# A change to a kernel

A Trainium2 kernel in Tile. Each change is traced through the code before it is run; then its result is given, and at the end why.

## The inputs

From the reference program:

~~~python
D_MODEL = 2048
BATCH = 1
SEQ = 512
DEPTH = 1
CHUNK = 64
D_MIX = D_MODEL
ATTN_WIDTH = D_MIX // 2
SSD_WIDTH = D_MIX - ATTN_WIDTH
ATTN_HEAD_DIM = 128
ATTN_Q_HEADS = ATTN_WIDTH // ATTN_HEAD_DIM
ATTN_KV_HEADS = 2
ROPE_THETA = 500000.0
ROPE_PARTIAL_DIV = 4
IDX_HEADS = 16
IDX_HEAD_DIM = 64
IDX_TOPK_MAX = 256
Q_BLOCK = 128
SSD_HEAD_DIM = 64
SSD_HEADS = SSD_WIDTH // SSD_HEAD_DIM
SSD_GROUPS = 4
SSD_HEADS_PER_GROUP = SSD_HEADS // SSD_GROUPS
SSD_STATE = 128
SSD_CONV = 4
SSD_CHUNK = CHUNK
SSD_XBC_WIDTH = SSD_WIDTH + 2 * SSD_GROUPS * SSD_STATE
DEEPNORM_ALPHA = (2.0 * DEPTH) ** 0.25
DEEPNORM_BETA = (8.0 * DEPTH) ** -0.25
LN_EPS = 1e-5
RMS_EPS = 1e-5
IN_WIDTHS = (
    ATTN_Q_HEADS * ATTN_HEAD_DIM,
    ATTN_KV_HEADS * ATTN_HEAD_DIM,
    ATTN_KV_HEADS * ATTN_HEAD_DIM,
    ATTN_WIDTH,
    IDX_HEADS * IDX_HEAD_DIM,
    IDX_HEAD_DIM,
    IDX_HEADS,
    SSD_WIDTH,
    SSD_XBC_WIDTH,
    SSD_HEADS,
)
IN_TOTAL = sum(IN_WIDTHS)
VALUE_COL = 2
def setup_inputs(seed=0):
    out = dict(first_inputs(seed))
    for name, value in second_inputs(seed + 1).items():
        if name != "x":
            out[name + "_2"] = value
    return out
def setup_inputs(seed=0):
    import zlib
    import numpy as np
    out = dict(_drawn_inputs(seed))
    spreads = {}
    factors = {'conv_b': 7.585,
     'ln_b': 3.834,
     'norm1_g_2': 5.291,
     'gm_norm_g_2': 8.0,
     'gm_bs_2': 4.269,
     'q_norm_g_2': 8.0,
     'k_norm_g_2': 8.0,
     'out_norm_g_2': 6.091,
     'norm2_g_2': 4.954,
     'b_group_2': 8.0,
     'b_route_2': 8.0}
    for name, (base, spread) in spreads.items():
        noise = np.random.default_rng([zlib.crc32(name.encode()), seed]).standard_normal(out[name].shape)
        drawn = base * np.exp(spread * noise) if base else spread * noise
        out[name] = __import__('jax').numpy.asarray(drawn.astype(out[name].dtype))
    for name, factor in factors.items():
        out[name] = (out[name] * factor).astype(out[name].dtype)
    return out
~~~

## The kernel

This version passes the check below. Parts that the changes do not touch are left out, as marked.

~~~python
import numpy as np
import concourse.bacc as bacc
import concourse.bass as bass
import concourse.bass_isa as bass_isa
import concourse.tile as tile
from concourse import mybir
from concourse.bass_utils import run_bass_kernel_spmd
F32 = mybir.dt.float32
F32R = mybir.dt.float32r
BF16 = mybir.dt.bfloat16
I32 = mybir.dt.int32
AF = mybir.ActivationFunctionType
OP = mybir.AluOpType
AX = mybir.AxisListType
PSUM = bass.MemoryType.PSUM
DRAM = bass.MemoryType.DRAM
S, D = 512, 2048
KT = 16
# ... lines 19 to 23 left out
class Kern:
# ... lines 25 to 29 left out
    def split(self, src, tag, shape=None, lo_eng=None, pool=None):
        nc, p = self.nc, pool or self.strm
        shape = shape or list(src.shape)
        hi = p.tile(shape, F32R, tag=tag + 'h', name=tag + 'h')
        lo = p.tile(shape, F32R, tag=tag + 'l', name=tag + 'l')
        self.split_into(hi, lo, src, lo_eng)
        return hi, lo
    def split_into(self, hi, lo, src, lo_eng=None):
        nc = self.nc
        nc.scalar.copy(hi, src)
        (lo_eng or nc.vector).tensor_tensor(lo, src, hi.bitcast(F32), OP.subtract)
    def wchunk(self, src, n=512):
        raw = self.strm.tile([128, 2, n], F32, tag='raw', name='raw', bufs=4)
        self.nc.sync.dma_start(raw, src)
        self.nlo = getattr(self, 'nlo', 0) + 1
        return self.split(raw, 'w', lo_eng=self.nc.gpsimd if self.nlo % 2 else None)
# ... lines 46 to 52 left out
    def sps(self):
        return self.pss.tile([128, 512], F32, tag='s', name='s')
    def t_part(self, ps, w, op, kc, first, last):
        for j, pj in enumerate(ps):
            for kk in range(2):
                c = slice(j * 128, j * 128 + 128)
                self.mm3(pj, (w[0][:, kk, c], w[1][:, kk, c]),
                         (op[kc][0][:, kk, :], op[kc][1][:, kk, :]),
                         first and kk == 0, last and kk == 1)
    def r_part(self, ps, w, op, kc, first, last, cols=slice(0, 512), toks=range(4)):
        for j in toks:
            for kk in range(2):
                t = slice(j * 128, j * 128 + 128)
# ... lines 66 to 77 stand in the diff
        y = self.small.tile([128, n], F32, tag='rs_y%d' % n, name='rs_y')
        t = self.small.tile([128, n], F32, tag='rs_t%d' % n, name='rs_t')
        yi = y.bitcast(I32)
        nc.vector.tensor_scalar(yi, m.bitcast(I32), 1, None, OP.logical_shift_right)
        nc.vector.tensor_scalar(yi, yi, -1, 0x5f3759df, OP.mult, OP.add)
        for _ in range(3):
            nc.vector.tensor_tensor(t, y, y, OP.mult)
            nc.vector.scalar_tensor_tensor(t, t, -0.5, m, OP.mult, OP.mult)
            nc.vector.scalar_tensor_tensor(y, t, 1.5, y, OP.add, OP.mult)
        return y
    def transposes(self, out, ins):
        for i, x in enumerate(ins):
            self.nc.tensor.transpose(out[:, i * 128:(i + 1) * 128], x, self.ident)
    def build(self):
        tc, nc, a = self.tc, self.nc, self.a
        with tc.tile_pool(name='const', bufs=1) as self.const, \
                tc.tile_pool(name='small', bufs=2) as self.small, \
                tc.tile_pool(name='strm', bufs=3) as self.strm, \
                tc.tile_pool(name='dram', bufs=1, space=DRAM) as self.dram, \
# ... lines 97 to 105 stand in the diff
                self.xr_cm = tc.tile_pool(name='xr', bufs=1, side='right', reuse_waits='tile')
                self.xr = self.xr_cm.__enter__()
                self.phase_b()
            if self.stop != 'x1':
                with tc.tile_pool(name='mx', bufs=1, reuse_waits='tile') as self.mx:
                    self.gather()
                    self.m0_cm.__exit__(None, None, None)
                    self.experts()
            self.xr_cm.__exit__(None, None, None)
    def constants(self):
        nc, a = self.nc, self.a
        self.cst = self.const.tile([128, a['cst'].shape[1]], F32, name='cst')
        nc.sync.dma_start(self.cst, a['cst'])
        self.ident = self.cst[:, 0:128]
        self.mask_le = self.cst[:, 128:256]
        self.mask_lt = self.cst[:, 256:384]
# ... lines 122 to 152 stand in the diff
        kw = dict(bufs=1, side='right', reuse_waits='tile')
        op = []
        ps_small = self.sps()
        ps0 = [self.gps() for _ in range(4)]
        for kc in range(8):
            raw = self.strm.tile([128, 2, 512], F32, tag='raw', name='raw', bufs=4)
            nc.sync.dma_start(raw, a['xT'][kc])
            o = self.op_tiles(kc)
            self.split_into(o[0], o[1], raw)
            op.append(o)
            w = self.wchunk(a['w_small'][kc], 128)
            self.t_part([ps_small], w, op, kc, kc == 0, kc == 7)
            w = self.wchunk(a['w_in'][0, kc])
            self.t_part(ps0, w, op, kc, kc == 0, kc == 7)
        self.opx = op
        vec = pa.tile([128, a['vec_a'].shape[1]], F32, name='vec_a')
        nc.sync.dma_start(vec, a['vec_a'])
        self.convw = vec[:, 0:80].rearrange('p (t k) -> p t k', k=5)
        self.normw = vec[:, 80:88]
        self.hv = pa.tile([16, 2], F32, name='hv')
        nc.sync.dma_start(self.hv, a['head_vec'])
# ... lines 174 to 180 stand in the diff
            nc.sync.dma_start(tabq, a['tab_q'])
            mask = [at.tile([128, 128 * (i + 1)], F32, name='mask%d' % i) for i in range(4)]
            nc.vector.memset(mask[0], 0.0)
            nc.vector.memset(mask[0][0:64, 64:128], NEG)
            kT = [at.tile([128, 512], F32, name='kT%d' % j) for j in range(2)]
            vh = at.tile([128, 4, 256], F32R, name='vh')
            vl = at.tile([128, 4, 256], F32R, name='vl')
            with tc.tile_pool(name='ix', **kw) as ix:
                self.small_block(ix, ps_small)
# ... lines 190 to 202 stand in the diff
                    for i in range(4):
                        self.attend(a2, g, i, qT, kT[g], vh, vl, mask[i], oT[g])
        z = []
        for b in range(2):
            ps = self.gemm('R', a['w_in'][5 + b], op)
# ... lines 208 to 230 stand in the diff
            for c in range(8):
                o = self.op_tiles(c)
                src = self.mixs[:, 2 * c:2 * c + 2, :] if c < 4 else oT[c // 2 - 2][:, (c % 2) * 2:(c % 2) * 2 + 2, :]
# ... lines 234 to 239 stand in the diff
        for kc in range(8):
            w = self.wchunk(self.a['w_in'][2, kc])
            self.t_part(ps[0:2], (w[0][:, :, 0:256], w[1][:, :, 0:256]), op, kc, kc == 0, kc == 7)
            for j in range(4):
                for kk in range(2):
                    t = slice(j * 128, j * 128 + 128)
                    o = ps[2 + j // 2][:, (j % 2) * 256:(j % 2) * 256 + 256]
                    self.mm3(o, (op[kc][0][:, kk, t], op[kc][1][:, kk, t]),
                             (w[0][:, kk, 256:512], w[1][:, kk, 256:512]),
                             kc == 0 and kk == 0 and j % 2 == 0, kc == 7 and kk == 1 and j % 2 == 1)
        for j in range(2):
            nc.scalar.copy(kT[j], ps[j])
# ... lines 252 to 261 left out
    def small_block(self, ix, ps):
        nc = self.nc
        self.kidx = ix.tile([64, 512], F32, name='kidx')
        nc.scalar.copy(self.kidx, ps[0:64])
        nc.scalar.copy(self.dt, ps[64:80])
        w = ix.tile([16, 512], F32, name='widx')
        nc.scalar.activation(w, ps[96:112], AF.Copy, scale=1.0 / 32.0)
        pt = self.sps()
        for i in range(4):
            nc.tensor.transpose(pt[:, i * 16:(i + 1) * 16], w[:, i * 128:(i + 1) * 128], self.ident[0:16, 0:16])
        self.wrow = self.pa.tile([128, 4, 16], F32, name='wrow')
        nc.scalar.copy(self.wrow, pt[:, 0:64].rearrange('p (i h) -> p i h', h=16))
    def dt_block(self, tmp):
        nc, pa, hv, dt = self.nc, self.pa, self.hv, self.dt
# ... lines 276 to 280 left out
        nc.scalar.activation(e, e, AF.Exp, scale=-1.0)
# ... lines 282 to 294 left out
        an = pa.tile([16, 1], F32, name='an')
# ... lines 296 to 305 left out
        self.ac_d = self.dram.tile([16, 512], F32, name='ac_d')
        nc.sync.dma_start(self.ac_d, ac)
        pt = self.sps()
# ... lines 309 to 311 left out
            nc.tensor.transpose(pt[:, 64 + i * 16:64 + (i + 1) * 16], ac[:, sl], self.ident[0:16, 0:16])
        self.dtr = pa.tile([128, 4, 16], F32, name='dtr')
        self.acr = pa.tile([128, 4, 16], F32, name='acr')
        nc.scalar.copy(self.dtr, pt[:, 0:64].rearrange('p (i h) -> p i h', h=16))
        nc.scalar.copy(self.acr, pt[:, 64:128].rearrange('p (i h) -> p i h', h=16))
        self.eac = pa.tile([128, 4, 16], F32, name='eac')
        nc.scalar.activation(self.eac, self.acr, AF.Exp)
        self.D('dtr', self.dtr)
        self.D('acr', self.acr)
    def conv_block(self, g, ps):
# ... lines 322 to 333 stand in the diff
                                               acc[:, d:], OP.mult, OP.add)
            nc.scalar.activation(u, acc, AF.Silu)
            out.append(u)
        return out
    def ssd_group(self, g, xbc, z):
        nc, p = self.nc, self.ssd
        hs = slice(g * 4, g * 4 + 4)
        bT, cT = xbc[2], xbc[3]
        xs = p.tile([128, 4, 256], F32, name='xs')
        for j in range(2):
            pt = self.sps()
            self.transposes(pt, [xbc[j][:, c * 128:(c + 1) * 128] for c in range(4)])
            nc.scalar.copy(xs[:, :, j * 128:(j + 1) * 128], pt.rearrange('p (c f) -> p c f', c=4))
        br = p.tile([128, 4, 128], F32, name='br')
        pt = self.sps()
        self.transposes(pt, [bT[:, c * 128:(c + 1) * 128] for c in range(4)])
        nc.scalar.copy(br, pt.rearrange('p (c f) -> p c f', c=4))
# ... lines 351 to 355 left out
        nc.vector.tensor_tensor(dec, alast, self.acr[:, :, hs], OP.subtract)
# ... lines 357 to 359 left out
        nc.vector.tensor_tensor(m, m, acs.to_broadcast([128, 4, 4, 128]), OP.subtract)
# ... lines 361 to 363 left out
        pc = self.sps()
        for c in range(4):
            sl = slice(c * 128, (c + 1) * 128)
            nc.tensor.matmul(pc[:, sl], lhsT=bT[:, sl], rhs=cT[:, sl], start=True, stop=True)
        nc.vector.tensor_tensor(cb, pc.rearrange('p (c l) -> p c l', c=4),
                                self.mask_le[:, None, :].to_broadcast([128, 4, 128]), OP.mult)
        for h in range(4):
            nc.vector.tensor_tensor(m[:, h], m[:, h], cb, OP.mult)
        x4 = xs.rearrange('p c (h d) -> p c h d', h=4)
        xdt = p.tile([128, 4, 4, 64], F32, name='xdt')
        nc.vector.tensor_tensor(xdt, x4, self.dtr[:, :, hs][:, :, :, None].to_broadcast([128, 4, 4, 64]), OP.mult)
# ... lines 375 to 381 stand in the diff
                c = cc * 2 + c2
                for h in range(4):
                    o = c2 * 256 + h * 64
                    nc.tensor.matmul(py[:, o:o + 64], lhsT=m[:, h, c, :], rhs=xdt[:, c, h, :], start=True, stop=True)
            nc.vector.tensor_tensor(y[:, cc * 2:cc * 2 + 2, :], py.rearrange('p (c f) -> p c f', c=2),
                                    xs[:, cc * 2:cc * 2 + 2, :], OP.add)
        hst = None
        for c in range(3):
            pst = self.sps()
            nc.tensor.matmul(pst[:, 0:256], lhsT=br[:, c, :], rhs=xdd[:, c].rearrange('p h d -> p (h d)'), start=True, stop=True)
            hn = p.tile([128, 4, 64], F32, tag='hst', name='hst', bufs=2)
            st = pst[:, 0:256].rearrange('p (h d) -> p h d', h=4)
            if hst is None:
                nc.scalar.copy(hn, st)
            else:
                nc.vector.tensor_tensor(hn, hst, cdec[:, c, :, None].to_broadcast([128, 4, 64]), OP.mult)
                nc.vector.tensor_tensor(hn, hn, st, OP.add)
            hst = hn
            nc.tensor.matmul(pst[:, 256:512], lhsT=cT[:, (c + 1) * 128:(c + 2) * 128], rhs=hst.rearrange('p h d -> p (h d)'),
                             start=True, stop=True)
            yo = p.tile([128, 4, 64], F32, tag='yo', name='yo', bufs=2)
            nc.vector.tensor_tensor(yo, pst[:, 256:512].rearrange('p (h d) -> p h d', h=4),
                                    self.eac[:, c + 1, hs][:, :, None].to_broadcast([128, 4, 64]), OP.mult)
            nc.vector.tensor_tensor(y[:, c + 1, :], y[:, c + 1, :], yo.rearrange('p h d -> p (h d)'), OP.add)
# ... lines 406 to 412 stand in the diff
        r = self.rsqrt(ss, 4)
        for c in range(4):
            nc.vector.tensor_scalar(y[:, c, :], y[:, c, :], r[:, c:c + 1], None, OP.mult)
        for j in range(2):
            pt = self.sps()
            self.transposes(pt, [y[:, c, j * 128:(j + 1) * 128] for c in range(4)])
            k = g * 2 + j
            nc.scalar.activation(self.mixs[:, k, :], pt, AF.Copy, scale=self.normw[:, k:k + 1])
    def op_tiles(self, c):
        return (self.op.tile([128, 2, 512], F32R, name='oph%d' % c, tag='oph%d' % c),
                self.op.tile([128, 2, 512], F32R, name='opl%d' % c, tag='opl%d' % c))
    def indexer(self, ix, score, ps):
# ... lines 425 to 431 left out
        for p in (0, 64):
            nc.scalar.copy(khh[p:p + 64], k)
            nc.vector.tensor_tensor(kll[p:p + 64], k, khh[0:64].bitcast(F32), OP.subtract)
        for b in range(2):
            if b == 1:
                ps = self.gemm('T', a['w_in'][1], op)
            for j in range(4):
                q = ix.tile([128, 512], F32, tag='qi', name='qi', bufs=4)
                nc.scalar.copy(q, ps[j])
                self.rope(q, tab, SHUF_I, 128, ix)
                for half in range(2):
# ... lines 443 to 445 left out
                    nc.scalar.copy(st[me], q[me])
                    nc.vector.tensor_tensor(st[ot], q[me], st[me].bitcast(F32), OP.subtract)
                    for i in (1, 2, 3):
                        n = 128 * (i + 1)
                        pl = self.sps()
# ... lines 451 to 461 left out
    def topk(self, at, score):
        nc = self.nc
        for i in (1, 2, 3):
            for _ in range(16):
# ... lines 466 to 471 left out
    def attend(self, a2, g, i, qT, kT, vh, vl, mask, oT):
# ... lines 473 to 475 left out
        ps = []
        for h in range(4):
            sp = self.sps()
# ... lines 479 to 487 left out
            ps.append(p)
        po = self.sps()
        for kb in range(i + 1):
            pt = self.sps()
            self.transposes(pt, [p[:, kb * 128:(kb + 1) * 128] for p in ps])
            t = self.split(pt, 'pT', pool=a2)
            d = slice(g * 128, g * 128 + 128)
            self.mm3(po, (vh[:, kb, d], vl[:, kb, d]), t, kb == 0, kb == i)
        nc.scalar.copy(oT[:, :, ts], po.rearrange('p (h f) -> p h f', h=4))
    def row_bcast(self, pool, src, n, name):
        t = pool.tile([128, n], F32, name=name)
        self.nc.sync.dma_start(t, src.broadcast_to([128, n]))
        return t
    def rows_to_op(self, x, ops, i):
        nc = self.nc
        for b in range(len(ops) // 2):
            pt = self.sps()
            self.transposes(pt, [x[:, (4 * b + j) * 128:(4 * b + j + 1) * 128] for j in range(4)])
            for u in range(2):
                src = pt[:, u * 256:(u + 1) * 256].rearrange('p (k t) -> p k t', k=2)
                o = ops[2 * b + u]
                ts = slice(i * 128, i * 128 + 128)
                self.split_into(o[0][:, :, ts], o[1][:, :, ts], src)
    def phase_b(self):
# ... lines 512 to 518 stand in the diff
            lnb = self.row_bcast(ln, a['ln_b'], 2048, 'lnb')
            g1 = self.row_bcast(ln, a['norm1_g'], 2048, 'g1')
            s1 = self.row_bcast(ln, self.mod[:, 2048:4096], 2048, 's1')
            nc.vector.scalar_tensor_tensor(g1, s1, 1.0, g1, OP.add, OP.mult)
            nc.sync.dma_start(s1, self.mod[:, 0:2048].broadcast_to([128, 2048]))
# ... lines 524 to 530 stand in the diff
                    nc.vector.bn_stats(st[:, i, b, :], r[:, i, c])
            oph = [self.op_tiles(c) for c in range(8)]
            for i in range(4):
                mv = ln.tile([128, 2], F32, tag='mv', name='mv', bufs=2)
                nc.vector.bn_aggr(mv, st[:, i].rearrange('p b s -> p (b s)'))
                nc.vector.tensor_scalar(mv[:, 1:2], mv[:, 1:2], 1e-5, None, OP.add)
                rs = self.rsqrt(mv[:, 1:2], 1)
                t = ln.tile([128, 2048], F32, tag='t', name='t', bufs=2)
                nc.vector.scalar_tensor_tensor(t, r[:, i, :], mv[:, 0:1], lng, OP.subtract, OP.mult)
                nc.vector.scalar_tensor_tensor(r[:, i, :], t, rs, lnb, OP.mult, OP.add)
                ss = ln.tile([128, 1], F32, tag='ss', name='ss', bufs=2)
# ... lines 542 to 550 left out
        with tc.tile_pool(name='b2', **kw) as b2:
            self.mixer2(b2, oph)
        self.m0_cm = tc.tile_pool(name='m0', **kw)
        self.m0 = self.m0_cm.__enter__()
        self.route()
        self.D('x2', r)
    def head_norm(self, pool, x, g, out, scale=1.0 / 128, eps=1e-6):
        nc = self.nc
        ss = pool.tile([128, 4], F32, tag='hn_ss', name='hn_ss', bufs=2)
        jk = pool.tile([128, 128], F32, tag='hn_jk', name='hn_jk')
        for h in range(4):
            nc.scalar.activation(jk, x[:, h * 128:(h + 1) * 128], AF.Square, accum_out=ss[:, h:h + 1])
        nc.vector.tensor_scalar(ss, ss, scale, eps, OP.mult, OP.add)
        rs = self.rsqrt(ss, 4)
        for h in range(4):
            c = slice(h * 128, h * 128 + 128)
            nc.vector.scalar_tensor_tensor(out[:, c], x[:, c], rs[:, h:h + 1], g[h], OP.mult, OP.mult)
    def mixer2(self, b2, op):
        tc, nc, a, r = self.tc, self.nc, self.a, self.r
# ... lines 570 to 580 stand in the diff
        tri = b2.tile([128, 128], F32R, name='tri')
        nc.vector.tensor_scalar(one, self.ident, 0.0, 1.0, OP.mult, OP.add)
        nc.vector.tensor_scalar(tri, self.mask_lt, -1.0, 1.0, OP.mult, OP.add)
        neg = b2.tile([128, 128], F32, name='neg')
        nc.vector.tensor_scalar(neg, self.mask_lt, -NEG, NEG, OP.mult, OP.add)
        o = b2.tile([128, 4, 512], F32, name='o2')
        with tc.tile_pool(name='sb', **kw) as sb:
            qk = []
            for b, g in ((0, gq), (1, gk)):
                ps = self.gemm('R', a['w_in_2'][b], op)
                xT = sb.tile([128, 4, 512], F32, name='qkT%d' % b)
                for i in range(4):
                    t = b2.tile([128, 512], F32, tag='row', name='row', bufs=3)
                    self.head_norm(b2, ps[i], [g] * 4, t)
                    pt = self.sps()
                    self.transposes(pt, [t[:, h * 128:(h + 1) * 128] for h in range(4)])
                    nc.scalar.copy(xT[:, :, i * 128:(i + 1) * 128], pt.rearrange('p (h t) -> p h t', h=4))
                qk.append(xT)
            ps = self.gemm('R', a['w_in_2'][2], op)
            v = sb.tile([128, 4, 512], F32, name='v2')
            for i in range(4):
                nc.scalar.copy(v[:, i, :], ps[i])
            for h in range(4):
# ... lines 604 to 609 stand in the diff
                t = b2.tile([128, 512], F32, tag='row', name='row', bufs=3)
                vn = b2.tile([128, 512], F32, tag='row', name='vn', bufs=3)
                nc.scalar.activation(t, ps[i], AF.Gelu)
                self.head_norm(b2, t, [gm[:, h * 128:(h + 1) * 128] for h in range(4)], vn)
                pt = self.sps()
                for g in range(4):
                    c = slice(g * 128, g * 128 + 128)
                    nc.tensor.matmul(pt[:, c], lhsT=ws[:, g, :], rhs=vn[:, c], start=True, stop=True)
                for g in range(4):
                    c = slice(g * 128, g * 128 + 128)
                    nc.vector.tensor_scalar(sg[:, i, c], pt[:, c], bs[:, g:g + 1], None, OP.add)
            ps = self.gemm('R', a['w_in_2'][4], op)
            opy = [self.op_tiles(c) for c in range(4)]
            for i in range(4):
                t = b2.tile([128, 512], F32, tag='row', name='row', bufs=3)
                self.head_norm(b2, o[:, i, :], [go[:, 512 + h * 128:512 + (h + 1) * 128] for h in range(4)], t)
                self.rows_to_op(t, opy[0:2], i)
            for i in range(4):
                t = b2.tile([128, 512], F32, tag='row', name='row', bufs=3)
                vn = b2.tile([128, 512], F32, tag='row', name='vn', bufs=3)
                nc.scalar.activation(t, ps[i], AF.Gelu)
                nc.vector.tensor_tensor(t, t, sg[:, i, :], OP.mult)
                self.head_norm(b2, t, [go[:, h * 128:(h + 1) * 128] for h in range(4)], vn)
                self.rows_to_op(vn, opy[2:4], i)
# ... lines 634 to 641 stand in the diff
            z = b2.tile([128, n], F32, tag='z%d' % kb, name='z')
            e = b2.tile([128, 512], F32, tag='e', name='e', bufs=2)[:, 0:n]
            nc.vector.tensor_scalar(z, pz[:, 0:n], SCALE, None, OP.mult)
            nc.scalar.activation(e, z, AF.Abs)
            nc.scalar.activation(e, e, AF.Exp, scale=-1.0)
# ... lines 647 to 671 stand in the diff
                nc.tensor.matmul(po[:, i * 128:(i + 1) * 128], lhsT=zs[kb][:, (i - kb) * 128:(i - kb + 1) * 128],
                                 rhs=v[:, kb, h * 128:(h + 1) * 128], start=kb == 0, stop=kb == i)
        nc.scalar.copy(o[:, :, h * 128:(h + 1) * 128], po.rearrange('p (i d) -> p i d', i=4))
    def route(self):
        nc, a, r, m0 = self.nc, self.a, self.r, self.m0
        gate = self.row_bcast(m0, self.mod[:, 4096:6144], 2048, 'gate1')
        col = m0.tile([128, 3, KT], F32, name='col')
        nc.sync.dma_start(col[:, 0, :], a['norm2_g'].rearrange('o (k p) -> p (o k)', p=128))
        nc.sync.dma_start(col[:, 1, :], self.mod[:, 8192:10240].rearrange('o (k p) -> p (o k)', p=128))
        nc.sync.dma_start(col[:, 2, :], self.mod[:, 6144:8192].rearrange('o (k p) -> p (o k)', p=128))
        nc.vector.scalar_tensor_tensor(col[:, 0, :], col[:, 1, :], 1.0, col[:, 0, :], OP.add, OP.mult)
        wr = m0.tile([128, KT, 36], F32, name='wr')
        nc.sync.dma_start(wr, a['w_route'])
        ws = m0.tile([128, KT, 36], F32, name='wrs')
        nc.vector.tensor_tensor(ws, wr, col[:, 0, :, None].to_broadcast([128, KT, 36]), OP.mult)
        br = m0.tile([1, 36], F32, name='br2')
        nc.sync.dma_start(br, a['b_route'])
        pc = self.sps()
        for k in range(KT):
            nc.tensor.matmul(pc[0:1, 0:36], lhsT=col[:, 2, k:k + 1], rhs=wr[:, k, :], start=k == 0, stop=k == KT - 1)
# ... lines 692 to 694 left out
        gs = self.row_bcast(m0, a['norm2_g'], 2048, 'g2')
        sh = self.row_bcast(m0, self.mod[:, 8192:10240], 2048, 's2')
        nc.vector.scalar_tensor_tensor(gs, sh, 1.0, gs, OP.add, OP.mult)
        nc.sync.dma_start(sh, self.mod[:, 6144:8192].broadcast_to([128, 2048]))
        lg = self.sps()
        ss = m0.tile([128, 4, 4], F32, name='ss2')
        for b in range(4):
            ps = self.gemm('R', a['w_out_2'][b], self.opy, nk=4)
            for i in range(4):
# ... lines 704 to 708 left out
                pt = self.sps()
                self.transposes(pt, [r[:, i, b * 512 + j * 128:b * 512 + (j + 1) * 128] for j in range(4)])
                xt = m0.tile([128, 512], F32, tag='xt', name='xt', bufs=2)
                nc.scalar.copy(xt, pt)
                for j in range(4):
                    k = b * 4 + j
                    nc.tensor.matmul(lg[:, i * 36:(i + 1) * 36], lhsT=xt[:, j * 128:(j + 1) * 128], rhs=ws[:, k, :],
                                     start=k == 0 and i == 0, stop=k == KT - 1 and i == 3)
# ... lines 717 to 724 left out
        self.h2 = self.dram.tile([512, 2048], F32, name='h2')
# ... lines 726 to 730 left out
        def new(name, n, dt=F32):
            return m0.tile([128, 4, n], dt, name=name)
        def bc(x, n):
            return x.to_broadcast([128, 4, n])
        iota = self.iota32[:, None, :].to_broadcast([128, 4, 32])
        iota_p = self.iota32p[:, None, :].to_broadcast([128, 4, 32])
        def first_max(x, n, oh, v, tag):
            e = new('e' + tag, n)
            ix = new('ix' + tag, 1)
# ... lines 740 to 745 left out
        G, gv, gd, pg = new('G', 4), new('gv', 1), new('gd', 4), new('pg', 1)
        first_max(gl, 4, G, gv, 'g')
        nc.vector.tensor_tensor(gd, gl, bc(gv, 4), OP.subtract)
# ... lines 749 to 751 left out
        el = new('el', 32)
        nc.vector.tensor_scalar(G, G, 1.0e30, NEG, OP.mult, OP.add)
        nc.vector.tensor_tensor(el.rearrange('p i (g e) -> p i g e', g=4), L[:, :, 4:36].rearrange('p i (g e) -> p i g e', g=4),
                                G[:, :, :, None].to_broadcast([128, 4, 4, 8]), OP.add)
        O1, O2, v1, v2 = new('O1', 32), new('O2', 32), new('v1', 1), new('v2', 1)
# ... lines 757 to 761 left out
        nc.vector.tensor_tensor(v2, v2, v1, OP.subtract)
# ... lines 763 to 767 left out
        mb = new('mb', 32, BF16)
# ... lines 769 to 773 left out
        pr = self.sps()
# ... lines 775 to 777 left out
        T = new('T', 32)
# ... lines 779 to 784 left out
        one = m0.tile([128, 32], F32, name='one32')
        nc.vector.memset(one, 1.0)
        st = m0.tile([128, 32], F32, name='start')
        nc.vector.tensor_tensor_scan(st, one, cnt, 0.0, OP.mult, OP.add)
        nc.vector.tensor_tensor(st, st, cnt, OP.subtract)
        pos = new('pos', 32)
        nc.vector.tensor_tensor(pos, pr[:, 0:128].rearrange('p (i e) -> p i e', i=4), off[:, 0:4, :], OP.add)
        nc.vector.tensor_tensor(pos, pos, st[:, None, :].to_broadcast([128, 4, 32]), OP.add)
# ... lines 793 to 804 left out
        self.tok = self.dram.tile([1024, 1], I32, name='tok')
# ... lines 806 to 810 left out
    def overflow_table(self, st, cnt):
        nc, m0 = self.nc, self.m0
        P = 8
# ... lines 814 to 816 left out
        one = m0.tile([P, 32], F32, name='nbone')
        v = m0.tile([P, 8], F32, name='nbv')
        nc.vector.memset(one, 1.0)
# ... lines 820 to 822 left out
        nc.vector.tensor_tensor_scan(t, one, nb, 0.0, OP.mult, OP.add)
# ... lines 824 to 827 left out
        nc.vector.tensor_tensor(v[:, 1:2], self.tokid[0:P, 0:1], v[:, 1:2], OP.subtract)
# ... lines 829 to 835 left out
        nc.vector.tensor_tensor(v[:, 3:4], v[:, 3:4], v[:, 1:2], OP.subtract)
# ... lines 837 to 842 left out
        self.ovf = self.dram.tile([P, 8], I32, name='ovf')
# ... lines 844 to 846 left out
    def gather(self):
        nc, m0 = self.nc, self.m0
        self.xg = self.mx.tile([128, KT, 1152], F32, name='xg')
# ... lines 850 to 852 left out
        for s in range(8):
# ... lines 854 to 856 left out
            for b in range(4):
                pt = self.sps()
# ... lines 859 to 863 left out
                else:
                    nc.scalar.copy(dst, src)
    def reg(self, ap, engines, hi):
        return self.nc.values_load(ap, engines=engines, min_val=0, max_val=hi,
# ... lines 868 to 872 left out
    def expert(self, ex, e, start, cnt=None, rows=None):
        nc, a = self.nc, self.a
        win = []
        for c in range(4):
            hi = ex.tile([128, 4, 128], F32R, tag='xh%d' % c, name='xh')
            lo = ex.tile([128, 4, 128], F32R, tag='xl%d' % c, name='xl')
            src = self.xg[:, 4 * c:4 * c + 4, bass.ds(start, 128)]
            nc.scalar.copy(hi, src)
            nc.vector.tensor_tensor(lo, src, hi.bitcast(F32), OP.subtract)
            win.append((hi, lo))
        pg = self.sps()
        for c in range(8):
            w = self.wchunk(self.pick(a['w_gu'], e, c))
            for kk in range(2):
                k = 2 * c + kk
                hi, lo = win[k // 4]
                self.mm3(pg, (hi[:, k % 4, :], lo[:, k % 4, :]), (w[0][:, kk, :], w[1][:, kk, :]), k == 0, k == KT - 1)
        h = ex.tile([128, 256], F32, tag='h', name='h', bufs=2)
        nc.scalar.activation(h, pg[:, 0:256], AF.Silu)
        nc.vector.tensor_tensor(h, h, pg[:, 256:512], OP.mult)
        pt = self.sps()
# ... lines 894 to 902 left out
        if rows is not None:
# ... lines 904 to 908 left out
    def experts(self):
        tc, nc, a, r = self.tc, self.nc, self.a, self.r
        kw = dict(bufs=1, side='right', reuse_waits='tile')
        E = mybir.EngineType
        self.ys = self.dram.tile([1152, 2048], F32, name='ys')
        with tc.tile_pool(name='ex', **kw) as ex:
            self.gate2 = self.row_bcast(ex, self.mod[:, 10240:12288], 2048, 'gate2')
# ... lines 916 to 937 left out
            for i in range(4):
                y = []
                for k in range(2):
# ... lines 941 to 943 left out
                    y.append(t)
# ... lines 945 to 948 left out
def _np(x):
    return np.asarray(x)
def _pack(w, n=512):
    K, N = w.shape
    return np.ascontiguousarray(w.reshape(K // 256, 2, 128, N // n, n).transpose(3, 0, 2, 1, 4))
def prep(i):
    f = np.float32
    o = {}
    x = _np(i['x'])[0]
    o['x'] = x.reshape(4, 128, 2048)
    o['xT'] = np.ascontiguousarray(x.reshape(512, 8, 2, 128).transpose(1, 3, 2, 0))
    st = np.cumsum((0,) + IN_W)
    w = _np(i['w_in'])[0]
    q, k, v, za, qi, ki, wi, zs, xbc, dt = [w[:, st[j]:st[j + 1]] for j in range(10)]
    sm = np.zeros((2048, 128), f)
# ... lines 964 to 967 left out
    cw, cb = _np(i['conv_w'])[0], _np(i['conv_b'])[0]
    c5 = np.concatenate([cw, cb[None]], 0)
    gx = [np.r_[g * 256:(g + 1) * 256, 1024 + g * 128:1024 + (g + 1) * 128, 1536 + g * 128:1536 + (g + 1) * 128]
          for g in range(4)]
    blocks = [qi[:, :512], qi[:, 512:], np.concatenate([k, v], 1), q[:, :512], q[:, 512:], zs[:, :512], zs[:, 512:]]
    blocks += [xbc[:, s] for s in gx] + [za[:, :512], za[:, 512:]]
    o['w_in'] = np.stack([_pack(b)[0] for b in blocks])
    gxa = np.concatenate(gx)
    va = np.zeros((128, 88), f)
    va[:, 0:80] = c5[:, gxa].reshape(5, 16, 128).transpose(2, 1, 0).reshape(128, 80)
    va[:, 80:88] = _np(i['ssd_norm_w'])[0].reshape(8, 128).T
    o['vec_a'] = va
    o['head_vec'] = np.ascontiguousarray(np.stack([_np(i['dt_bias'])[0], _np(i['a_log'])[0]], 1))
    o['d_skip'] = _np(i['d_skip'])
    p = np.arange(128)
    i32 = np.tile(np.arange(32)[None], (128, 1))
    o['cst'] = np.concatenate([np.eye(128), p[:, None] <= p[None], p[:, None] < p[None], i32, i32 + 64,
                               p[:, None] + 128 * np.arange(4)[None]], 1).astype(f)
    def table(dim, rows):
        rot = dim // 4
        half = rot // 2
        inv = (np.float32(500000.0) ** (-np.arange(half, dtype=f) * f(2.0) / f(rot))).astype(f)
        ang = (np.arange(512, dtype=f)[None] * inv[:, None]).astype(f).astype(np.float64)
        c, s = np.ones((dim, 512)), np.zeros((dim, 512))
        c[:half] = c[half:rot] = np.cos(ang)
        s[:half], s[half:rot] = -np.sin(ang), np.sin(ang)
        reps = -(-rows // dim)
        return np.stack([np.tile(c, (reps, 1))[:rows], np.tile(s, (reps, 1))[:rows]], 1).astype(f)
# ... lines 996 to 1003 stand in the diff
                 ('k_norm_g', 'k_norm_g_2'), ('out_norm_g', 'out_norm_g_2'), ('gm_norm_g', 'gm_norm_g_2')):
        o[n] = _np(i[m])
    w2 = _np(i['w_in_2'])[0]
    o['w_in_2'] = np.concatenate([_pack(w2[:, s:s + 512]) for s in (1024, 1536, 2048, 512, 0)], 0)
    wo = _np(i['w_out_2'])[0]
    o['w_out_2'] = _pack(np.concatenate([wo[512:], wo[:512]], 0))
    o['gm_ws'] = np.ascontiguousarray(_np(i['gm_ws_2'])[0].transpose(2, 0, 1))
    o['norm2_g'] = _np(i['norm2_g_2'])
    wr = np.concatenate([_np(i['w_group_2'])[0], _np(i['w_route_2'])[0]], 1)
    o['w_route'] = np.ascontiguousarray(wr.reshape(16, 128, 36).transpose(1, 0, 2))
    o['b_route'] = np.concatenate([_np(i['b_group_2']), _np(i['b_route_2'])], 1)
    gu = np.stack([_np(i['w_gate_2'])[0], _np(i['w_up_2'])[0]], 2)
    o['w_gu'] = np.ascontiguousarray(gu.reshape(32, 8, 2, 128, 512).transpose(0, 1, 3, 2, 4))
    o['w_dn'] = np.ascontiguousarray(_np(i['w_down_2'])[0].reshape(32, 2, 128, 4, 512).transpose(0, 3, 2, 1, 4))
    o['gm_bs'] = np.ascontiguousarray(_np(i['gm_bs_2'])[0].T)
    return o
def kernel(**inputs):
    arrays = prep(inputs)
    nc = bacc.Bacc("TRN2", target_bir_lowering=False, num_devices=1)
    aps = {n: nc.dram_tensor("in_" + n, v.shape, mybir.dt.from_np(v.dtype), kind="ExternalInput").ap()
           for n, v in arrays.items()}
    aps['out'] = nc.dram_tensor("out", (4, 128, D), F32, kind="ExternalOutput").ap()
# ... lines 1026 to 1029 left out
    return np.asarray(r.results[0]["out"]).reshape(1, S, D)
~~~

## The check

Each version is built for the chip and then run in the instruction-level simulator with its race detector on. The run must end, and the outputs must be finite and agree with the reference within bounds. A version can fail by a data race, a semaphore race, a deadlock, NaN or inf, wrong values, a read of memory that it has not written, or a refusal by the build. The simulator fills memory that was never written with NaN and refuses most reads of bytes that still belong to an earlier tile. Tile gives a tile its slot at its first write; tiles of one tag take their slots in the order in which the code first writes them, while other ready work may be reordered; a deadlock over slots is found when the kernel is built.

## Change 1, to the kernel above

~~~diff
--- before.py
+++ after.py
@@ -66,12 +66,13 @@
                 self.mm3(ps[j], (op[kc][0][:, kk, t], op[kc][1][:, kk, t]),
                          (w[0][:, kk, cols], w[1][:, kk, cols]),
                          first and kk == 0, last and kk == 1)
-    def gemm(self, kind, wsrc, op, nk=8):
+    def gemm(self, kind, wsrc, op, nk=8, bg=2):
         ps = [self.gps() for _ in range(4)]
         part = self.t_part if kind == 'T' else self.r_part
         for kc in range(nk):
             w = self.wchunk(wsrc[kc])
             part(ps, w, op, kc, kc == 0, kc == nk - 1)
+            self.bg(bg)
         return ps
     def rsqrt(self, m, n):
         nc = self.nc
@@ -97,9 +98,9 @@
                 tc.tile_pool(name='psg', bufs=4, space=PSUM) as self.psg, \
                 tc.tile_pool(name='pss', bufs=4, space=PSUM) as self.pss:
             self.constants()
-            with tc.tile_pool(name='op', bufs=1) as self.op:
-                with tc.tile_pool(name='modp', bufs=1, side='right', reuse_waits='tile') as self.modp, \
-                        tc.tile_pool(name='pa', bufs=1, side='right', reuse_waits='tile') as self.pa:
+            with tc.tile_pool(name='modp', bufs=1) as self.modp, tc.tile_pool(name='op', bufs=1) as self.op:
+                self.bg_steps = self.modulation()
+                with tc.tile_pool(name='pa', bufs=1, side='right', reuse_waits='tile') as self.pa:
                     self.phase_a()
                 if self.stop in ('ssd', 'attn'):
                     return
@@ -122,31 +123,28 @@
         self.iota32 = self.cst[:, 384:416]
         self.iota32p = self.cst[:, 416:448]
         self.tokid = self.cst[:, 448:452]
-    def mod_segment(self, s, pool=False):
-        with self.tc.high_priority(offset=-400):
-            self._mod_segment(s, pool)
-    def _mod_segment(self, s, pool):
+    def modulation(self):
         nc, p = self.nc, self.modp
-        if s == 0:
-            c = self.const.tile([128, KT], F32, name='c_in')
-            nc.sync.dma_start(c, self.a['c'])
-            self.c_silu = self.const.tile([128, KT], F32, name='c_silu')
-            nc.scalar.activation(self.c_silu, c, AF.Silu)
-            self.mod = self.dram.tile([1, 12 * 1024], F32, name='mod')
-        acc = p.tile([128, 1024], F32, tag='macc', name='macc')
-        nc.gpsimd.memset(acc, 0.0)
-        nc.sync.dma_start(acc[0:2], self.a['mod_add'][s])
-        for k in range(KT):
-            w = self.strm.tile([128, 1024], F32, tag='raw', name='wm', bufs=4)
-            nc.sync.dma_start(w, self.a['w_mod'][s, k])
-            ck = self.c_silu[:, k:k + 1]
-            if pool:
-                nc.scalar.activation(w, w, AF.Copy, scale=ck)
-                nc.gpsimd.tensor_tensor(acc, acc, w, OP.add)
-            else:
-                nc.vector.scalar_tensor_tensor(acc, w, ck, acc, OP.mult, OP.add)
-        nc.gpsimd.partition_all_reduce(acc, acc, 128, bass_isa.ReduceOp.add)
-        nc.sync.dma_start(self.mod[:, s * 1024:(s + 1) * 1024], acc[0:1])
+        c = self.const.tile([128, KT], F32, name='c_in')
+        nc.sync.dma_start(c, self.a['c'])
+        c_silu = self.const.tile([128, KT], F32, name='c_silu')
+        nc.scalar.activation(c_silu, c, AF.Silu)
+        self.mod = self.dram.tile([1, 12 * 1024], F32, name='mod')
+        for s in range(24):
+            acc = p.tile([128, 512], F32, tag='macc', name='macc')
+            nc.gpsimd.memset(acc, 0.0)
+            nc.sync.dma_start(acc[0:2], self.a['mod_add'][s])
+            for k in range(KT):
+                w = p.tile([128, 512], F32, tag='wm', name='wm', bufs=2)
+                nc.sync.dma_start(w, self.a['w_mod'][s, k])
+                nc.vector.scalar_tensor_tensor(acc, w, c_silu[:, k:k + 1], acc, OP.mult, OP.add)
+                if k == KT - 1:
+                    nc.gpsimd.partition_all_reduce(acc, acc, 128, bass_isa.ReduceOp.add)
+                    nc.sync.dma_start(self.mod[:, s * 512:(s + 1) * 512], acc[0:1])
+                yield
+    def bg(self, n):
+        for _ in range(n):
+            next(self.bg_steps, None)
     def phase_a(self):
         tc, nc, a = self.tc, self.nc, self.a
         pa = self.pa
@@ -174,7 +172,6 @@
         self.dskip = pa.tile([128, 16], F32, name='dskip')
         nc.sync.dma_start(self.dskip, a['d_skip'].broadcast_to([128, 16]))
         qT = [pa.tile([128, 512], F32, tag='q%d' % h, name='qT') for h in range(8)]
-        oT = [pa.tile([128, 4, 512], F32, name='oT%d' % g) for g in range(2)]
         self.dt = pa.tile([16, 512], F32, name='dt')
         with tc.tile_pool(name='at', **kw) as at:
             tabq = at.tile([32, 2, 512], F32, name='tab_q')
@@ -190,13 +187,15 @@
                 self.indexer(ix, mask, ps0)
                 self.kv_block(ix, tabq, kT, vh, vl)
                 self.topk(at, mask)
+            ol_cm = tc.tile_pool(name='ol', bufs=1, reuse_waits='tile')
+            ol = ol_cm.__enter__()
+            oT = [ol.tile([128, 4, 512], F32, name='oT%d' % g) for g in range(2)]
             with tc.tile_pool(name='a2', **kw) as a2:
                 for g in range(2):
                     ps = self.gemm('T', a['w_in'][3 + g], op)
                     for j in range(4):
                         nc.scalar.copy(qT[4 * g + j], ps[j])
                         self.rope(qT[4 * g + j], tabq, SHUF_Q, 32, a2)
-                    self.mod_segment(g, True)
                     if g == 0:
                         with tc.tile_pool(name='tmp', **kw) as tmp:
                             self.dt_block(tmp)
@@ -208,23 +207,18 @@
             z.append([pa.tile([128, 512], F32, tag='q%d' % (4 * b + j), name='z') for j in range(4)])
             for j in range(4):
                 nc.scalar.activation(z[b][j], ps[j], AF.Silu)
-            self.mod_segment(2 + b, False)
         with tc.tile_pool(name='ssd', **kw) as self.ssd:
             self.mixs = self.ssd.tile([128, 8, 512], F32, name='mixs')
             for g in range(4):
                 xs = self.conv_block(g, self.gemm('T', a['w_in'][7 + g], op))
-                if g:
-                    self.mod_segment(3 + g, g == 2)
                 self.ssd_group(g, xs, [z[g // 2][j][:, (g % 2) * 256:(g % 2) * 256 + 256] for j in range(4)])
             self.D('mixs', self.mixs)
             for g in range(2):
                 ps = self.gemm('T', a['w_in'][11 + g], op)
                 for j in range(4):
-                    zt = self.ssd.tile([128, 512], F32, tag='cacc', name='zt', bufs=2)
+                    zt = self.ssd.tile([128, 512], F32, tag='cacc', name='zt')
                     nc.scalar.activation(zt, ps[j], AF.Silu)
                     nc.vector.tensor_tensor(oT[g][:, j, :], oT[g][:, j, :], zt, OP.mult)
-                if g == 0:
-                    self.mod_segment(7, False)
             self.D('oT0', oT[0])
             self.D('oT1', oT[1])
             newop = []
@@ -234,6 +228,7 @@
                 self.split_into(o[0], o[1], src)
                 newop.append(o)
             self.opm = newop
+        ol_cm.__exit__(None, None, None)
     def kv_block(self, ix, tabq, kT, vh, vl):
         nc, op = self.nc, self.opx
         ps = [self.gps() for _ in range(4)]
@@ -322,12 +317,12 @@
         nc = self.nc
         us, out = [], []
         for j in range(4):
-            u = self.ssd.tile([128, 512], F32, tag='cu%d' % j, name='cu')
+            u = self.ssd.tile([128, 512], F32, tag='cu%d' % j, name='cu', bufs=1 + j // 2)
             nc.scalar.copy(u, ps[j])
             us.append(u)
         for j in range(4):
             t, u = g * 4 + j, us[j]
-            acc = self.ssd.tile([128, 512], F32, tag='cacc', name='cacc', bufs=2)
+            acc = self.ssd.tile([128, 512], F32, tag='cacc', name='cacc')
             nc.scalar.activation(acc, u, AF.Identity, scale=self.convw[:, t, 3:4], bias=self.convw[:, t, 4:5])
             for d in (1, 2, 3):
                 nc.vector.scalar_tensor_tensor(acc[:, d:], u[:, :512 - d], self.convw[:, t, 3 - d:4 - d],
@@ -375,7 +370,7 @@
         xdd = p.tile([128, 4, 4, 64], F32, name='xdd')
         nc.gpsimd.tensor_tensor(xdd, xdt, dec[:, :, :, None].to_broadcast([128, 4, 4, 64]), OP.mult)
         nc.gpsimd.tensor_tensor(x4, x4, self.dskip[:, None, hs][:, :, :, None].to_broadcast([128, 4, 4, 64]), OP.mult)
-        y = p.tile([128, 4, 256], F32, name='y')
+        y = xs
         for cc in range(2):
             py = self.sps()
             for c2 in range(2):
@@ -406,7 +401,7 @@
         ss = p.tile([128, 4], F32, name='ss')
         for c in range(4):
             nc.gpsimd.tensor_tensor(y[:, c, :], y[:, c, :], z[c], OP.mult)
-        sq = p.tile([128, 256], F32, name='sq')
+        sq = p.tile([128, 256], F32, tag='yo', name='sq', bufs=2)
         for c in range(4):
             nc.scalar.activation(sq, y[:, c, :], AF.Square, accum_out=ss[:, c:c + 1])
         nc.vector.tensor_scalar(ss, ss, 1.0 / 256, 1e-5, OP.mult, OP.add)
@@ -512,7 +507,7 @@
         tc, nc, a = self.tc, self.nc, self.a
         kw = dict(bufs=1, side='right', reuse_waits='tile')
         r = self.r = self.xr.tile([128, 4, 2048], F32, name='r')
-        with tc.tile_pool(name='modp2', **kw) as self.modp, tc.tile_pool(name='ln', **kw) as ln:
+        with tc.tile_pool(name='ln', **kw) as ln:
             for i in range(4):
                 nc.sync.dma_start(r[:, i, :], a['x'][i])
             lng = self.row_bcast(ln, a['ln_g'], 2048, 'lng')
@@ -524,7 +519,6 @@
             st = ln.tile([128, 4, 4, 6], F32, name='st')
             for b in range(4):
                 ps = self.gemm('R', a['w_out'][b], self.opm)
-                self.mod_segment(8 + b, b == 1)
                 for i in range(4):
                     c = slice(b * 512, b * 512 + 512)
                     nc.vector.scalar_tensor_tensor(r[:, i, c], r[:, i, c], ALPHA, ps[i], OP.mult, OP.add)
@@ -570,11 +564,6 @@
         kw = dict(bufs=1, side='right', reuse_waits='tile')
         gq = self.row_bcast(b2, a['q_norm_g'], 128, 'gq')
         gk = self.row_bcast(b2, a['k_norm_g'], 128, 'gk')
-        go = self.row_bcast(b2, a['out_norm_g'], 1024, 'go')
-        gm = self.row_bcast(b2, a['gm_norm_g'], 512, 'gm')
-        ws = b2.tile([128, 4, 128], F32, name='ws')
-        nc.sync.dma_start(ws, a['gm_ws'])
-        nc.vector.tensor_tensor(ws, ws, self.mask_le[:, None, :].to_broadcast([128, 4, 128]), OP.mult)
         bs = b2.tile([128, 4], F32, name='bs')
         nc.sync.dma_start(bs, a['gm_bs'])
         one = b2.tile([128, 128], F32R, name='one')
@@ -604,6 +593,11 @@
                 self.stick(sb, h, qk[0][:, h, :], qk[1][:, h, :], v, o, one, tri, neg)
         self.D('o2', o)
         with tc.tile_pool(name='b3', **kw) as b3:
+            go = self.row_bcast(b3, a['out_norm_g'], 1024, 'go')
+            gm = self.row_bcast(b3, a['gm_norm_g'], 512, 'gm')
+            ws = b3.tile([128, 4, 128], F32, name='ws')
+            nc.sync.dma_start(ws, a['gm_ws'])
+            nc.vector.tensor_tensor(ws, ws, self.mask_le[:, None, :].to_broadcast([128, 4, 128]), OP.mult)
             sg = b3.tile([128, 4, 512], F32, name='sg')
             ps = self.gemm('R', a['w_in_2'][3], op)
             for i in range(4):
@@ -634,8 +628,9 @@
         self.opy = opy
     def stick(self, b2, h, qT, kT, v, o, one, tri, neg):
         nc = self.nc
-        zs, sph, spl = [], [], []
-        for kb in range(4):
+        zs = [None] * 4
+        later = None
+        for kb in (3, 2, 1, 0):
             n = 512 - kb * 128
             pz = self.sps()
             nc.tensor.matmul(pz[:, 0:n], lhsT=kT[:, kb * 128:(kb + 1) * 128], rhs=qT[:, kb * 128:], start=True, stop=True)
@@ -647,25 +642,27 @@
             nc.scalar.activation(e, e, AF.Ln, bias=1.0)
             nc.vector.scalar_tensor_tensor(e, z, 0.0, e, OP.max, OP.add)
             nc.vector.tensor_tensor(e[:, 0:128], e[:, 0:128], self.mask_lt, OP.mult)
-            hi = b2.tile([128, n], F32R, tag='sph%d' % kb, name='sph')
-            lo = b2.tile([128, n], F32R, tag='spl%d' % kb, name='spl')
+            hi = b2.tile([128, 512], F32R, tag='sph', name='sph', bufs=2)[:, 0:n]
+            lo = b2.tile([128, 512], F32R, tag='spl', name='spl', bufs=2)[:, 0:n]
             self.split_into(hi, lo, e)
-            zs.append(z)
-            sph.append(hi)
-            spl.append(lo)
-        for kb in range(4):
-            n = 512 - kb * 128
             pS = self.sps()
-            nc.tensor.matmul(pS[:, 0:n], lhsT=tri, rhs=sph[kb], start=True, stop=False)
-            nc.tensor.matmul(pS[:, 0:n], lhsT=tri, rhs=spl[kb], start=False, stop=kb == 3)
-            for k2 in range(kb + 1, 4):
-                d = (k2 - kb) * 128
-                nc.tensor.matmul(pS[:, d:n], lhsT=one, rhs=sph[k2], start=False, stop=False)
-                nc.tensor.matmul(pS[:, d:n], lhsT=one, rhs=spl[k2], start=False, stop=k2 == 3)
-            z = zs[kb]
+            nc.tensor.matmul(pS[:, 0:n], lhsT=tri, rhs=hi, start=True, stop=False)
+            nc.tensor.matmul(pS[:, 0:n], lhsT=tri, rhs=lo, start=False, stop=True)
             nc.vector.tensor_tensor(z, z, pS[:, 0:n], OP.subtract)
+            if later is not None:
+                nc.vector.tensor_tensor(z[:, 128:], z[:, 128:], later[:, 0:n - 128], OP.subtract)
+            if kb:
+                pO = self.sps()
+                nc.tensor.matmul(pO[:, 0:n], lhsT=one, rhs=hi, start=True, stop=False)
+                nc.tensor.matmul(pO[:, 0:n], lhsT=one, rhs=lo, start=False, stop=True)
+                new = b2.tile([128, 384], F32, tag='later', name='later', bufs=2)
+                nc.scalar.copy(new[:, 0:n], pO[:, 0:n])
+                if later is not None:
+                    nc.vector.tensor_tensor(new[:, 128:n], new[:, 128:n], later[:, 0:n - 128], OP.add)
+                later = new
             nc.vector.tensor_tensor(z[:, 0:128], z[:, 0:128], neg, OP.add)
             nc.scalar.activation(z, z, AF.Exp)
+            zs[kb] = z
         po = self.sps()
         for i in range(4):
             for kb in range(i + 1):
@@ -996,8 +993,8 @@
     o['tab_i'] = table(64, 128)
     o['tab_q'] = table(128, 32)
     o['c'] = np.ascontiguousarray(_np(i['c_2']).reshape(16, 128).T)
-    o['w_mod'] = np.ascontiguousarray(_np(i['w_mod_2']).reshape(16, 128, 12, 1024).transpose(2, 0, 1, 3))
-    o['mod_add'] = np.ascontiguousarray(np.stack([_np(i['b_mod_2']), _np(i['mod_layer_2'])[0]]).reshape(2, 12, 1024).transpose(1, 0, 2))
+    o['w_mod'] = np.ascontiguousarray(_np(i['w_mod_2']).reshape(16, 128, 24, 512).transpose(2, 0, 1, 3))
+    o['mod_add'] = np.ascontiguousarray(np.stack([_np(i['b_mod_2']), _np(i['mod_layer_2'])[0]]).reshape(2, 24, 512).transpose(1, 0, 2))
     wo = _np(i['w_out'])[0]
     o['w_out'] = _pack(np.concatenate([wo[1024:], wo[:1024]], 0))
     for n, m in (('ln_g', 'ln_g'), ('ln_b', 'ln_b'), ('norm1_g', 'norm1_g_2'), ('q_norm_g', 'q_norm_g_2'),
~~~

### Trace

**Step 1. The hunks in order.**
- `gemm` gains `bg=2` and calls `self.bg(bg)` after each `kc`.
- `build`: `modp` becomes a left pool opened outside `op`; `self.bg_steps = self.modulation()`.
- `modulation` is a generator over 24 segments of 512 columns, with tags `macc` (1 slot) and `wm` (2 slots); `bg` advances it.
- Every `mod_segment` call is removed, in `phase_a` and `phase_b`.
- `oT` moves to a left pool `ol`; `zt` and `cacc` drop to one slot; `cu%d` gets `1 + j // 2` slots.
- `ssd_group`: `y = xs`; `sq` shares tag `yo`.
- `modp2` is removed; `go`, `gm`, `ws` move to `b3`.
- `stick` runs `kb` from 3 down to 0, with a carried `later` tile and one-off `sph`/`spl` slots.
- `prep` reshapes `w_mod` and `mod_add` to 24 x 512.

**Step 2. The generator.** One `next` does one `k`: a load into `wm` and one `scalar_tensor_tensor` into `acc`. At `k == KT - 1` the all-reduce and the DMA into `self.mod[:, s * 512:(s + 1) * 512]` come before `yield`. So segment s is stored once call 16(s+1) has returned. The first call also runs the setup, including `self.mod = self.dram.tile(...)`. All 24 segments need 384 calls. The host arrays match: `w_mod[s, k]` is [128, 512] and `mod_add[s]` is [2, 512].

**Step 3. Are there enough calls before each read of `self.mod`?** Each `gemm` with `nk=8` makes 8 x 2 = 16 calls, which is one segment.
- `phase_a`: `w_in[1]` in `indexer` is 1 gemm, `3 + g` is 2, `5 + b` is 2, `7 + g` is 4 and `11 + g` is 2. That is 11 gemms, 176 calls, segments 0 to 10. Blocks 0 and 2 use explicit loops over `wchunk` and `t_part`, without `bg`. The 13 blocks stacked in `w_in` are all accounted for.
- `phase_b` reads columns 0 to 4095, segments 0 to 7, needing 128 calls. 176 have been made, so this read is covered.
- `w_out`: 4 gemms, 64 calls, total 240.
- `mixer2`: 5 gemms over `w_in_2`, 80 calls, total 320, segments 0 to 19.
- `route` reads 4096:6144 (segments 8 to 11), 8192:10240 (16 to 19) and 6144:8192 (12 to 15). The highest needs 320 calls, and exactly 320 have returned. Covered with nothing spare.

**Step 4. The last read.** `route` runs `self.gemm('R', a['w_out_2'][b], self.opy, nk=4)` for 4 values of `b`: 4 x 4 x 2 = 32 calls, total 352. That finishes segments 20 and 21, since 352 / 16 = 22 segments. Segments 22 and 23 cover columns 11264 to 12287.

`experts` opens with `self.gate2 = self.row_bcast(ex, self.mod[:, 10240:12288], 2048, 'gate2')`, which needs segments 20 to 23, or 384 calls. Is there something that drains the other 32? `bg` is a new method and `bg_steps` a new name, so unchanged lines that are left out had no such method to call. The only added caller is in `gemm`. The gemms over every stacked block have been counted, and `expert` uses `wchunk` and `mm3` directly. `modp` has also closed by then, because its `with` ends after `phase_b`, at the indentation before `if self.stop != 'x1'`. The generator is left suspended after segment 21.

The removed code issued segments 8 to 11 of 1024 columns in the `w_out` loop through `self.mod_segment(8 + b, b == 1)`, so segment 11 (11264 to 12287) used to be stored before `experts`. Nothing now stores those 1024 columns of the DRAM tile, and `gate2` loads them into all 128 partitions. No missing wait is involved: the bytes have no writer in the program.

**Step 5. Could the build stop first, over slots?** `macc` has one slot, and its next tile is written by `memset` after the previous segment's store, whose instructions were already emitted before that `yield`. `wm` tiles are each consumed by the next Vector instruction. In `conv_block`, `cacc` is read by the Silu into `u` before the next `acc` is first written. `cu0` and `cu1` with one slot wait for the previous group's `xbc[0]` and `xbc[1]`, whose transposes come in the `ssd_group` call already issued. No cycle is visible.

**Step 6. `y = xs`.** `xdt` reads `x4` before `x4` is scaled in place. Later `y` slices are written by an add that takes the same slice of `xs` as an elementwise input. The state loop uses `xdd`, `br` and `cT`, none of them `xs`. The next group's `xs` waits for the final transposes of `y`. `sq` at 256 fp32 is the same size as `yo` at 4 x 64, and is first written after the last `yo` is consumed.

**Step 7. `stick`.** For `kb = 3`, n = 128, `later` is None and `new[:, 0:128]` holds the column sums of block 3. For `kb = 2`, n = 256: `z[:, 128:]` subtracts `later[:, 0:128]`, aligned to query block 3; `new[:, 128:256]` adds `later[:, 0:128]`. For `kb = 1`, n = 384, which fits `new`. For `kb = 0`, n = 512, `z[:, 128:]` takes `later[:, 0:384]`, and `if kb` skips the sum. This matches the removed `k2` sums. Each accumulation into `pS` and `pO` starts with `start=True` in its own `sps` tile, and each Vector instruction has at most one PSUM input. `zs[kb]` is filled before `po`.

**Step 8. Pools.** `ol` opens on the left after `op` and exits before `op`; the right pools nest separately. `newop` reads `oT` before the exit. `modp` holds three 2 KiB tiles, 6 KiB per partition; a full space total cannot be formed from the printed lines. `go`, `gm` and `ws` are loaded in `b3` before their first use there.

**Step 9. Forecast.** The certain fault on every schedule is the load of `gate2` from columns 11264 to 12287 of `mod`, which no instruction writes: 352 generator calls against 384 needed. The simulator's fill there is NaN, which would go on to the output, but the read of unwritten memory comes first. The space total is the only remaining doubt about an earlier stop.

Verdict before the run: it reads memory that it has not written, or goes out of bounds (chance of passing: 3 in 100).

### Result

The version produced NaN or inf.

~~~text
NonfiniteError: mod_764 has 131072 nan elements, 50%
~~~

## Trying a fix

Step 4 found this. The message's 131072 NaN elements at 50% are half of a 128 x 2048 transfer, as in `gate2`: columns 11264 to 12287. The repair must supply the missing 32 calls before `modp` closes; `bg=4` in `route` gives 320 + 64 = 384.

~~~diff
--- before.py
+++ after.py
@@ -697,5 +697,5 @@
         ss = m0.tile([128, 4, 4], F32, name='ss2')
         for b in range(4):
-            ps = self.gemm('R', a['w_out_2'][b], self.opy, nk=4)
+            ps = self.gemm('R', a['w_out_2'][b], self.opy, nk=4, bg=4)
             for i in range(4):
                 c = slice(b * 512, b * 512 + 512)
~~~

The four short gemms now make 4 x 4 x 4 = 64 calls, so segments 20 to 23 are all stored before `gate2` is loaded. No tag, slot or pool is added, so the space total stays. The count is exact, with no spare call. The remaining risk is a fault after `gate2` that the NaN stop hid, such as in the reuse of `modp` bytes by `mx`. Chance of passing: 90 in 100.

The patched version passed the check.

The pass confirms that 32 more generator calls cure the fault: segments 22 and 23 are now stored before `gate2` is loaded. It also removes the forecast's doubt about a later fault in the check; the patched version was not run on a chip. Nothing of the change is given up, but no call is spare. With a drain such as `self.bg(384)` after `self.phase_b()`, while `modp` is open, the load of `gate2` would not depend on the count; the reads in `route` still would, since they need their 320 calls earlier.

## Why change 1 failed

The rule comes from the code: a generator advances only when it is called, so instructions behind a `yield` that is never resumed are not in the program, and no wait can order a load after them. Before the change, each `mod_segment` call emitted its whole segment at once, and the last came in the `w_out` loop, ahead of `experts`. A chip would be harmed too (not run), since half of `gate2` would be whatever that DRAM held.

The trace in hindsight. The forecast found the right fault, but its verdict named a read of unwritten memory and the run ended as NaN or inf. Step 4 decided it, with the counts of step 3 beneath it.

Step 1 is false in "one-off `sph`/`spl` slots": both tags have `bufs=2`, two slots reused over four blocks. Step 6's list for the state loop leaves out `y[:, c + 1, :]`, which the loop reads and writes and which is now `xs`; this is harmless, since that slice's old `xs` values are consumed by the earlier add.

Step 9 is false in "but the read of unwritten memory comes first": the check reported the NaN fill itself, under `mod_764`, and no separate refusal of the read came before it.

Step 4's use of left-out lines is sound for direct calls, because unchanged lines could not call the new `bg`. A left-out call of `gemm` would have advanced the generator too; the message settles this, since 131072 NaN elements in 128 partitions are 1024 columns, the two segments that the count of 352 leaves out. The first result settles step 9's doubt about space: the build did not stop first. The pass of the patched version, whose pools are the same, agrees with steps 5 to 8 that the other hunks are harmless together.

To carry over. When work moves into a generator advanced from other loops, count the advances made before each read of its results, and compare the total with the number of steps which that read needs, including the last read after the last loop that advances it.
